# A change to a kernel

A Trainium2 kernel in raw Bass. Each change is traced through the code before it is run; then its result is given, and at the end why.

## The inputs

From the reference program:

~~~python
D_MODEL = 1024
BATCH = 1
SEQ = 512
DEPTH = 2
HEAD_DIM = 64
H_A = D_MODEL // HEAD_DIM
KV_A = 4
G_A = H_A // KV_A
WINDOW_A = 128
BLOCK_A = 128
H_B = D_MODEL // HEAD_DIM
DILATED_GROUPS = ((128, 1), (512, 4), (2048, 16))
N_GROUPS_B = len(DILATED_GROUPS)
BLOCK_B = 64
D_FF = -(-8 * D_MODEL // (3 * 256)) * 256
RMS_EPS = 1e-6
NEG = -1e30
DEPTH_2 = 1
CTX_LEN = 256
GRID_W = 64
H_M = 8
D_HM = 64
W_M = H_M * D_HM
H_R = 8
D_HR = 64
W_R = H_R * D_HR
MIX_W = W_M + W_R
W_LORA = 64
A_LORA = 64
G_LORA = 128
CONV_K = 3
CONV_CH = 2 * W_M + 3 * W_R
SECTION_WIDTHS = (W_M, W_M, W_R, W_R, W_R, W_M, W_M, 4 * H_M, W_LORA, W_LORA, A_LORA, G_LORA)
IN_COLS = sum(SECTION_WIDTHS)
SPLIT_POINTS = tuple(int(v) for v in np.cumsum(SECTION_WIDTHS)[:-1])
CHUNK = 64
N_GROUPS = 4
E_PER_GROUP = 8
N_EXPERTS = N_GROUPS * E_PER_GROUP
TOP_K_IN_GROUP = 2
D_EXPERT = 512
MOE_BLOCK = 256
ALPHA = (2.0 * DEPTH_2) ** 0.25
BETA = (8.0 * DEPTH_2) ** -0.25
DECAY_SCALE = math.exp(-0.5)
def setup_inputs(seed=0):
    out = dict(first_inputs(seed))
    for name, value in second_inputs(seed + 1).items():
        if name != "x":
            out[name + "_2"] = value
    return out
def setup_inputs(seed=0):
    import zlib
    import numpy as np
    out = dict(_drawn_inputs(seed))
    spreads = {}
    factors = {'norm_mix': 3.337,
     'sink_a': 21.344,
     'ctx_2': 3.955,
     'c_ctx_2': 3.542,
     'm_bias_i_2': 14.157,
     'm_bias_f_2': 2.698,
     'm_norm_w_2': 4.641,
     'r_kk_2': 138.409,
     'r_ka_2': 3.158,
     'r_norm_w_2': 4.119,
     'r_norm_b_2': 19.394,
     'ln2_b_2': 2.823,
     'rt_g_b_2': 19.681,
     'rt_e_b_2': 14.563}
    for name, (base, spread) in spreads.items():
        noise = np.random.default_rng([zlib.crc32(name.encode()), seed]).standard_normal(out[name].shape)
        drawn = base * np.exp(spread * noise) if base else spread * noise
        out[name] = jnp.asarray(drawn.astype(out[name].dtype))
    for name, factor in factors.items():
        out[name] = (out[name] * factor).astype(out[name].dtype)
    return out
~~~

## The kernel

This version passes the check below. Parts that the changes do not touch are left out, as marked.

~~~python
from contextlib import ExitStack
import numpy as np
import concourse.bass as bass
from concourse import mybir
F32 = mybir.dt.float32
F32R = mybir.dt.float32r
U32 = mybir.dt.uint32
FLAG = mybir.dt.bfloat16
ALU = mybir.AluOpType
ACT = mybir.ActivationFunctionType
AX = mybir.AxisListType
P = 128
D = 1024
DC = D // P
T = 512
TT = T // P
DH = 64
HEADS = 16
D_FF = -(-8 * D // (3 * 256)) * 256
FC = D_FF // P
BLOCKS = 16
UNIT = BLOCKS * P
RING = 4
EPS = 1e-6
FAR = 1e33
U_QKV_A = 12 * DC // BLOCKS
U_OUT = DC * DC // BLOCKS
U_GATE_UP = FC
# ... lines 29 to 35 stand in the diff
        self.hi_ready, self.lo_ready = hi_ready, lo_ready
        self.at, self.split, self.whole_units = 0, 0, 0
    def arrived(self, pe, j, i):
        n = self.at + i
        pe.wait_ge(self.loaded[n % RING], 16 * (j + (n // RING + 1)))
        return self.ring[n % RING]
    def write_hi(self, act, j, i):
        n = self.at + i
        act.wait_ge(self.loaded[n % RING], 16 * (j + (n // RING + 1)))
        if n >= 2:
            act.wait_ge(self.used, j * RING + (n - 1))
        act.copy(self.hi[n % 2][:, :], self.ring[n % RING][:, :]).then_inc(self.hi_ready, 1)
    def write_hi_by(self, dve, i):
        n = self.at + i
        dve.wait_ge(self.loaded[n % RING], 16 * (n // RING + 1))
        dve.wait_ge(self.used, n - 1)
        dve.tensor_copy(self.hi[n % 2][:, :], self.ring[n % RING][:, :]).then_inc(self.hi_ready, 1)
    def write_lo(self, pool, j, i):
        n = self.at + i
        pool.wait_ge(self.hi_ready, j * RING + (self.split_at(n) + 1))
        pool.tensor_tensor(self.lo[n % RING][:, :], self.ring[n % RING][:, :],
                           self.hi[n % 2][:, :].bitcast(F32), ALU.subtract).then_inc(self.lo_ready, 1)
    def split_at(self, n):
        return n - self.whole_units
    def end(self, units, ahead=0):
        self.at += units
        self.split = ahead
    def parts(self, pe, j, i):
        n = self.at + i
        pe.wait_ge(self.lo_ready, j * RING + (self.split_at(n) + 1))
        return self.hi[n % 2], self.lo[n % RING]
    def halves(self, i):
        n = self.at + i
        return self.hi[n % 2], self.lo[n % RING]
    def load(self, sp, n):
        sp.dma_start(self.ring[n % RING][:, :], self.stream[n]).then_inc(self.loaded[n % RING], 16)
    def feed(self, sp, units, ahead=RING, first=0, rounds=0, between=None):
        def one(j, i):
            n = self.at + i
            sp.wait_ge(self.used, j * RING + (n + 1))
            sp.dma_start(self.ring[n % RING][:, :], self.stream[j * RING + (n + RING)]).then_inc(
                self.loaded[n % RING], 16)
# ... lines 78 to 91 left out
def over(eng, count, step, body, least=2):
    whole = count // step if count // step >= least else 0
    if whole:
        with eng.Fori(0, whole) as j:
# ... lines 96 to 103 left out
class Core:
    def __init__(self, nc):
        self.nc, self.retired = nc, []
    def semaphores(self, name, names):
        fresh = [self.nc.alloc_semaphore(f"{name}_{n}") for n in names]
        if self.retired:
            self.nc.clear_and_free_semaphores(self.retired)
        self.retired = fresh
        return fresh
class Normed:
    NAMES = ("h_hi_ready", "h_lo_ready", "summed", "mean_ready", "root_ready", "rstd_ready", "turned", "columns_ready")
    def __init__(self, ctx, nc, c, x, h, gain, name, columns=0, fresh=False):
        self.c, self.x, self.h, self.gain, self.columns, self.fresh = c, x, h, gain, columns, fresh
        self.squares = ctx.enter_context(nc.sbuf_tensor(f"{name}_squares", [P, 2, T], F32)) if fresh else None
    def names(self):
        return self.NAMES + (Squares.NAMES if self.fresh else ())
    def use(self, semaphores):
        n = len(self.NAMES)
        (self.h_hi_ready, self.h_lo_ready, self.summed, self.mean_ready, self.root_ready, self.rstd_ready, self.turned,
         self.columns_ready) = semaphores[:n]
        if self.fresh:
            self.sq = Squares(self.c, self.x, self.squares, semaphores[n:n + 2])
        return semaphores[len(self.names()):]
    def gain_of(self, k):
        return self.c.cols[:, self.gain + k:self.gain + k + 1]
    def scalar(self, act, k):
        if self.fresh:
# ... lines 131 to 135 left out
    def vector(self, dve, between=None):
        c = self.c
        for k in range(DC):
            dve.wait_ge(self.h_hi_ready, k + 1)
            dve.scalar_tensor_tensor(out=self.h[1][:, k, :], in0=self.x[:, k, :], scalar=self.gain_of(k), in1=self.h[0][:, k, :].bitcast(F32),
                                     op0=ALU.mult, op1=ALU.subtract).then_inc(self.h_lo_ready, 1)
            if k == 6 and not self.fresh:
                self.mean(dve)
        if self.fresh:
            between(dve)
            for k in range(DC):
                self.sq.add(dve, k)
            self.mean(dve)
        dve.wait_ge(self.root_ready, 1)
        dve.reciprocal(c.rstd[:, :], c.rstd[:, :]).then_inc(self.rstd_ready, 1)
        dve.wait_ge(self.rstd_ready, 1)
        if self.columns and not self.fresh:
            self.take_columns(dve)
# ... lines 154 to 162 left out
    def tensor(self, pe):
        if self.fresh:
# ... lines 165 to 173 left out
class Squares:
    NAMES = ("squared", "added_up")
# ... lines 176 to 190 left out
def ffn_stage(nc, c, w, h, x, gain, name, next_gain=None, ahead=1, rows=()):
    with ExitStack() as ctx:
        def sb(n, shape, dt=F32):
            return ctx.enter_context(nc.sbuf_tensor(f"{name}_{n}", shape, dt))
        hidden = sb("hidden_hi", [P, FC, T], F32R), sb("hidden_lo", [P, FC, T], F32R)
        silu, whole = sb("silu", [P, 2, T]), sb("whole", [P, 2, T])
        normed, squares_of = Normed(ctx, nc, c, x, h, gain, name), sb("squares", [P, 2, T])
# ... lines 198 to 202 left out
        gate_done, silu_ready, whole_ready, hidden_hi_ready, hidden_ready, down_done, added = normed.use(rest)
        bank = c.bank
        units = U_GATE_UP + U_DOWN
        with nc.Block() as block:
# ... lines 207 to 218 left out
            def _(pool):
                over(pool, units - w.split + ahead, RING, lambda j, i: w.write_lo(pool, j, w.split + i))
            @block.tensor
            def _(pe):
                def gate_up(first, j, i):
                    unit = w.parts(pe, j, first + i)
                    if first + i >= 2:
                        pe.wait_ge(whole_ready, j * RING + (first + i - 1))
                    for half in range(2):
                        for k in range(DC):
# ... lines 229 to 231 left out
                            m = product(pe, bank[2 * (i % 2) + half][:, :], [part[:, b:b + P] for part in unit],
# ... lines 233 to 239 left out
                for m_ in range(DC):
                    if m_ >= 2:
                        pe.wait_ge(added, m_ - 1)
                    for k in range(FC):
                        b = m_ * FC + k
                        if b % BLOCKS == 0:
                            unit = w.parts(pe, 0, FC + b // BLOCKS)
# ... lines 247 to 249 left out
                        m = product(pe, bank[4 + m_ % 2][:, :], [part[:, q:q + P] for part in unit],
# ... lines 251 to 253 left out
                        elif k == FC - 1:
# ... lines 255 to 261 left out
            def _(act):
                for k in range(DC):
                    normed.scalar(act, k)
                w.write_hi(act, 0, 1)
                normed.root(act)
                def one(j, i):
                    act.wait_ge(gated, j * RING + (i + 1))
                    act.activation(silu[:, i % 2, :], silu[:, i % 2, :], ACT.Silu).then_inc(silu_ready, 1)
                    w.write_hi(act, j, i + 2)
                    act.wait_ge(whole_ready, j * RING + (i + 1))
                    act.copy(hidden[0][:, j * RING + i, :], whole[:, i % 2, :]).then_inc(hidden_hi_ready, 1)
                over(act, FC, RING, one)
                at = FC + 2
                for m_ in range(DC):
                    until = min(units + ahead, FC + (FC * (m_ + 1) - 1) // BLOCKS + 2)
                    for n in range(at, until):
                        w.write_hi(act, 0, n)
# ... lines 279 to 282 left out
            def _(dve):
                normed.vector(dve)
                def one(j, i):
# ... lines 286 to 293 left out
                    dve.tensor_tensor(hidden[1][:, j * RING + i, :], whole[:, i % 2, :], hidden[0][:, j * RING + i, :].bitcast(F32),
                                      ALU.subtract).then_inc(hidden_ready, 1)
# ... lines 296 to 315 left out
class ContextNorm:
    NAMES = ("ctx_summed", "ctx_mean_ready", "ctx_centered", "ctx_squared", "ctx_square_summed", "ctx_var_ready", "ctx_root_ready",
             "ctx_rstd_ready", "ctx_scaled", "ctx_placed", "ctx_hi_ready", "ctx_lo_ready", "ctx_stored")
    def __init__(self, c, src, parts, rows, scale, shift, kept):
        self.c, self.src, self.parts, self.rows, self.scale, self.shift, self.kept = c, src, parts, rows, scale, shift, kept
        self.squares = parts[1][:, :, :].bitcast(F32)
    def use(self, semaphores):
        (self.summed, self.mean_ready, self.centered, self.squared, self.square_summed, self.var_ready, self.root_ready, self.rstd_ready,
         self.scaled, self.placed, self.hi_ready, self.lo_ready, self.stored) = semaphores
    def store(self, sp):
        sp.wait_ge(self.hi_ready, DC)
        sp.dma_start(self.kept[0], self.parts[0][:, :, :].bitcast(F32)).then_inc(self.stored, 16)
        sp.wait_ge(self.lo_ready, DC)
# ... lines 329 to 338 left out
    def center(self, dve):
# ... lines 340 to 342 left out
        for k in range(DC):
            dve.tensor_tensor(self.src[:, k, :], self.src[:, k, :], self.rows[:, 0, :], ALU.subtract).then_inc(self.centered, 1)
# ... lines 345 to 353 left out
    def low(self, dve):
        for k in range(DC):
            dve.wait_ge(self.hi_ready, k + 1)
            dve.tensor_tensor(self.parts[1][:, k, :], self.src[:, k, :], self.parts[0][:, k, :].bitcast(F32), ALU.subtract).then_inc(self.lo_ready, 1)
# ... lines 358 to 364 left out
    def place(self, act):
        for k in range(DC):
            act.wait_ge(self.scaled, k + 1)
            act.activation(self.src[:, k, :], self.src[:, k, :], ACT.Identity, bias=self.shift(k), scale=self.scale(k)).then_inc(self.placed, 1)
            if k >= 1:
                self.high(act, k - 1)
        self.high(act, DC - 1)
    def high(self, act, k):
        act.wait_ge(self.placed, k + 1)
        act.copy(self.parts[0][:, k, :], self.src[:, k, :]).then_inc(self.hi_ready, 1)
def out_stage(nc, c, w, o, parts, x, name, kept=None, context=None):
    BANKS = 7 if context else 8
    with ExitStack() as ctx:
        chunk_done, added, o_hi_ready, o_ready, x_back, squared, added_up, *more = c.semaphores(
            name, ("chunk_done", "added", "o_hi_ready", "o_ready", "x_back", "squared", "added_up") + (ContextNorm.NAMES if context else ()))
        sq = Squares(c, x, ctx.enter_context(nc.sbuf_tensor(f"{name}_squares", [P, 2, T], F32)), (squared, added_up))
        bank = c.bank
        if context:
            context.use(more)
        with nc.Block() as block:
# ... lines 385 to 397 left out
            def _(pool):
                for n in range(w.split, U_OUT):
                    w.write_lo(pool, 0, n)
            @block.scalar
            def _(act):
                for k in range(DC):
                    act.copy(parts[0][:, k, :], o[:, k, :]).then_inc(o_hi_ready, 1)
                w.write_hi(act, 0, 1)
                if context:
                    context.square(act)
                w.write_hi(act, 0, 2)
                w.write_hi(act, 0, 3)
                for m_ in range(DC):
# ... lines 411 to 414 left out
                    if m_ == 6:
                        w.write_hi(act, 0, U_OUT)
# ... lines 417 to 419 left out
            def _(pe):
                for m_ in range(DC):
                    if m_ % 2 == 0:
                        unit = w.parts(pe, 0, m_ // 2)
                    if m_ >= BANKS:
                        pe.wait_ge(added, m_ - BANKS + 1)
                    for k in range(DC):
# ... lines 427 to 429 left out
                        m = product(pe, bank[m_ % BANKS][:, :], [part[:, b:b + P] for part in unit], [part[:, k, :] for part in parts],
                                    k == 0, k == DC - 1)
                    m.then_inc((chunk_done, w.used)[m_ % 2], 1)
# ... lines 433 to 437 left out
            def _(dve):
                for k in range(DC):
                    dve.wait_ge(o_hi_ready, k + 1)
                    dve.tensor_tensor(parts[1][:, k, :], o[:, k, :], parts[0][:, k, :].bitcast(F32), ALU.subtract).then_inc(o_ready, 1)
                if context:
                    context.center(dve)
                if kept is not None:
                    dve.wait_ge(x_back, 16)
                for m_ in range(DC):
                    if m_ % 2 == 0:
                        dve.wait_ge(chunk_done, m_ // 2 + 1)
                    else:
                        dve.wait_ge(w.used, w.at + m_ // 2 + 1)
                    dve.tensor_tensor(x[:, m_, :], x[:, m_, :], bank[m_ % BANKS][:, :], ALU.add).then_inc(added, 1)
                    if m_ >= 1:
                        sq.add(dve, m_ - 1)
                    if m_ == 6:
                        dve.wait_ge(w.lo_ready, w.split_at(w.at + U_OUT))
                        w.write_lo(dve, 0, U_OUT)
                    if context and m_ == 3:
                        context.scale_rows(dve)
                    if context and m_ == 4:
                        context.low(dve)
                sq.add(dve, DC - 1)
    w.end(U_OUT, 1)
def project_a_stage(nc, c, w, h, x, x_of, ident, gain, q, k_, v, scale, constants):
    KVC = 2
    bank = c.bank
# ... lines 466 to 473 stand in the diff
                for k in range(DC):
                    sp.dma_start(x[:, k, :], x_of[:, k, :]).then_inc(c.x_loaded[k], 16)
                w.load(sp, 1)
                sp.dma_start(c.ident[:, :], ident).then_inc(c.ident_loaded, 16)
                for n in range(2, RING):
                    w.load(sp, n)
                sp.dma_start(scale[0], scale[1]).then_inc(scale_loaded, 16)
                for to, of in constants:
                    sp.dma_start(to, of).then_inc(constants_loaded, 16)
                w.feed(sp, U_QKV_A)
# ... lines 484 to 489 stand in the diff
            def _(pe):
# ... lines 491 to 497 stand in the diff
                    if m_ == 5:
                        pe.wait_ge(c.ident_loaded, 16)
                        normed.turn(pe)
                    if m_ >= 4:
                        pe.wait_ge(copied, m_ - 3)
                    for k in range(DC):
                        if m_ == 0:
                            pe.wait_ge(normed.h_lo_ready, k + 1)
                        b = (m_ % 2 * DC + k) * P
                        m = product(pe, bank[m_ % 4][:, :], [part[:, b:b + P] for part in unit], [part[:, k, :] for part in h],
                                    k == 0, k == DC - 1)
                    m.then_inc((chunk_done, w.used)[m_ % 2], 1)
                unit = w.parts(pe, 0, U_QKV_A - 1)
                pe.wait_ge(normed.columns_ready, 1)
                for t in range(TT):
                    for k in range(DC):
                        m = product(pe, bank[4 + t][:, 0:2 * P], [part[:, k, t * P:(t + 1) * P] for part in h],
                                    [part[:, 2 * k * P:2 * (k + 1) * P] for part in unit], k == 0, k == DC - 1)
# ... lines 516 to 524 stand in the diff
                    normed.sq.square(act, k)
                normed.root(act)
                for n in range(2, U_QKV_A):
# ... lines 528 to 535 stand in the diff
                        normed.take_columns(dve)
                    if m_ % 2 == 0:
                        dve.wait_ge(chunk_done, m_ // 2 + 1)
                    else:
                        dve.wait_ge(w.used, w.at + m_ // 2 + 1)
                    if m_ < DC:
                        dve.scalar_tensor_tensor(out=q[:, m_, :], in0=bank[m_ % 4][:, :], scalar=scale[0][:, m_:m_ + 1], in1=c.rstd[:, :],
                                                 op0=ALU.mult, op1=ALU.mult).then_inc(copied, 1)
                    else:
                        dve.tensor_tensor(k_[:, m_ - DC, :], bank[m_ % 4][:, :], c.rstd[:, :], ALU.mult).then_inc(copied, 1)
                for t in range(TT):
                    if t < TT - 1:
                        dve.wait_ge(v_done, t + 1)
                    else:
                        dve.wait_ge(w.used, w.at + U_QKV_A)
                    dve.tensor_scalar(v[:, t, :], bank[4 + t][:, 0:2 * P], c.rstd_columns[:, 0, t:t + 1], None, ALU.mult).then_inc(v_copied, 1)
    w.end(U_QKV_A)
ADA_TILES = 4
ADA_WIDE = P // ADA_TILES
class Modulation:
    NAMES = ("cleared", "spread_ready", "pick_ready", "rows_turned", "strips_added", "mod_ready", "mod1_ready")
    def __init__(self, ctx, nc, c, w, cond, bias, mod, mod1):
        def sb(n, shape):
            return ctx.enter_context(nc.sbuf_tensor(f"ada_{n}", shape, F32))
        self.c, self.w, self.cond, self.bias, self.mod, self.mod1 = c, w, cond, bias, mod, mod1
        self.n_out = 6 * DC
        self.groups = U_ADA // 2
        self.spread, self.pick, self.rows = sb("spread", [P, DC, ADA_WIDE]), sb("pick", [P, ADA_WIDE]), sb("rows", [P, self.n_out * P])
    def use(self, semaphores):
        self.cleared, self.spread_ready, self.pick_ready, self.rows_turned, self.strips_added, self.mod_ready, self.mod1_ready = semaphores
# ... lines 566 to 570 left out
    def tensor(self, pe, n):
# ... lines 572 to 575 left out
        unit = self.w.arrived(pe, 0, n)
        for q in range(ADA_TILES):
            m = pe.matmul(self.c.bank[7][q * ADA_WIDE:(q + 1) * ADA_WIDE, :], self.spread[:, n % 2 * ADA_TILES + q, :], unit[:, q * T:(q + 1) * T],
# ... lines 579 to 603 left out
def attention_stage(nc, c, w, items, name, sink, project=None, modulation=None):
# ... lines 605 to 610 left out
    with ExitStack() as ctx:
        def sb(n, shape):
            return ctx.enter_context(nc.sbuf_tensor(f"{name}_{n}", shape, F32))
# ... lines 614 to 621 left out
        if modulation:
            modulation.use(more)
# ... lines 624 to 636 left out
        def PT_parts(i, half):
            at, parts = 0, []
            for place in PT(i, half):
                wide = min(place.shape[-1], items[i].keys - at)
                parts.append((place, at, wide))
                at += wide
            return parts
# ... lines 644 to 652 left out
        with nc.Block() as block:
# ... lines 654 to 661 left out
            if project:
                @block.gpsimd
                def _(pool):
                    for n in range(w.split, project.units):
                        w.write_lo(pool, 0, n)
            @block.tensor
            def _(pe):
                def pair_chunk(pair, j, ks=range(DC)):
                    n = pair * per + j
                    if ks[0] == 0:
# ... lines 672 to 674 left out
                        w.parts(pe, 0, n // 2)
                    unit = w.halves(n // 2)
                    for k in ks:
                        b = (n % 2 * DC + k) * P
                        m = product(pe, project.bank_of(pair, j), [part[:, b:b + P] for part in unit],
# ... lines 680 to 694 left out
                def values(i):
# ... lines 696 to 699 left out
                    for n, parts in enumerate(it.values):
                        for half, (value, t, first, last) in enumerate(parts):
# ... lines 702 to 706 left out
                for i in range(N + LAG + 1):
                    chunks = chunks_after(i)
                    if i < N:
# ... lines 710 to 712 left out
                        for n, parts in enumerate(it.scores):
                            if project and i % in_pair == 0:
                                pe.wait_ge(pair_chunk_copied, i // in_pair * per + 2 * n + 2)
                            for half, to, lhs, rhs, at in parts:
# ... lines 717 to 736 left out
            def _(dve):
# ... lines 738 to 757 left out
                for i in range(N + LAG + 1):
                    if i < N:
# ... lines 760 to 768 left out
                        if sink is not None:
                            at = it.heads[0]
                            dve.tensor_tensor(sunk[:, i, :], sink[:, at:it.heads[1] + 1:it.heads[1] - at], top[:, i, :],
                                              ALU.subtract).then_inc(sink_shifted, 1)
# ... lines 773 to 785 left out
                    if i == N + 1:
                        if project:
                            dve.wait_ge(w.lo_ready, w.split_at(w.at + project.units))
# ... lines 789 to 796 left out
            def _(act):
# ... lines 798 to 805 left out
                for i in range(N + LAG):
# ... lines 807 to 818 left out
                    if i >= LAG:
                        if i - LAG >= 1:
                            act.wait_ge(out_done, i - LAG)
                        for half in HALVES:
                            act.wait_ge(turned, 2 * (i - LAG) + half + 1)
                            for place, at, wide in PT_parts(i - LAG, half):
                                copied = act.copy(probT[:, half, at:at + wide], place[:, 0:wide])
                            copied.then_inc(probT_ready, 1)
# ... lines 827 to 869 left out
class ProjectB:
# ... lines 871 to 875 left out
    def copy(self, eng, w, pair, j, done, copied):
        n = pair * self.chunks + j
        if n % 2 == 0:
            eng.wait_ge(done, n // 2 + 1)
        else:
            eng.wait_ge(w.used, w.at + n // 2 + 1)
        src, dst, rstd = self.bank_of(pair, j), self.qk[pair % 2][:, j, :], self.c.rstd[:, :]
        if j != 1:
            src, rstd = (v.rearrange("p (i r) -> p r i", r=4) for v in (src, rstd))
            dst = dst.rearrange("p (r i) -> p r i", r=4)
        if j % 2 == 0:
            eng.scalar_tensor_tensor(out=dst, in0=src, scalar=self.scale[:, pair:pair + 1], in1=rstd, op0=ALU.mult, op1=ALU.mult).then_inc(copied, 1)
        else:
            eng.tensor_tensor(dst, src, rstd, ALU.mult).then_inc(copied, 1)
def values_b_stage(nc, c, w, h, x, gain, v, dist, constants):
    with ExitStack() as ctx:
        normed = Normed(ctx, nc, c, x, h, gain, "v_b", columns=2)
        whole_dist = ctx.enter_context(nc.sbuf_tensor("whole_dist", [P, TT, WIDE_B], F32))
        copied_act, copied_dve, dist_loaded, dist_ready, constants_loaded = normed.use(c.semaphores(
# ... lines 895 to 897 left out
        with nc.Block() as block:
            @block.sync
            def _(sp):
                sp.dma_start(whole_dist[:, :, :], dist[1]).then_inc(dist_loaded, 16)
                for to, of in constants:
                    sp.dma_start(to, of).then_inc(constants_loaded, 16)
                w.feed(sp, U_V_B)
                sp.wait_ge(constants_loaded, 16 * len(constants))
# ... lines 906 to 910 left out
            def _(pe):
                normed.tensor(pe)
                for n in range(6):
# ... lines 914 to 920 left out
                    for k in range(DC):
                        if k % 4 == 0:
                            unit = w.parts(pe, 0, 2 * n + k // 4)
# ... lines 924 to 933 left out
            def _(act):
# ... lines 935 to 938 left out
                for n in range(6):
# ... lines 940 to 948 left out
                    if n == 2:
                        act.wait_ge(dist_loaded, 16)
                        act.copy(dist[0], whole_dist[:, :, :]).then_inc(dist_ready, 1)
# ... lines 952 to 963 left out
CTX = 256
# ... lines 965 to 975 left out
U_IN_COLUMNS = 14
# ... lines 977 to 983 left out
class Entry:
    NAMES = ("zeroed", "mean_ready", "floor_ready", "power_ready", "power_root_ready", "x_scale_ready", "centered", "squared", "square_summed", "power_turned",
# ... lines 986 to 991 left out
    def use(self, semaphores):
        (self.zeroed, self.mean_ready, self.floor_ready, self.power_ready, self.power_root_ready, self.x_scale_ready, self.centered, self.squared,
         self.square_summed, self.power_turned, self.var_ready, self.var_root_ready, self.scale_ready, self.scaled, self.placed, self.h_hi_ready, self.h_lo_ready,
         self.x_ready, self.loaded, self.stored) = semaphores
    def load(self, sp):
        for to, of in self.loads:
            sp.dma_start(to, of).then_inc(self.loaded, 16)
# ... lines 999 to 1001 left out
    def finish(self, sp):
        sp.wait_ge(self.loaded, 16 * len(self.loads))
# ... lines 1004 to 1012 left out
    def scalar(self, act, between):
# ... lines 1014 to 1023 left out
        for k in range(DC):
# ... lines 1025 to 1027 left out
            act.copy(self.h[0][k][:, CTX:TA], self.z[:, k, :]).then_inc(self.h_hi_ready, 1)
# ... lines 1029 to 1036 left out
    def vector(self, dve, w):
        c = self.c
        dve.tensor_scalar(self.mean, c.bank[7], 1.0 / D, None, ALU.mult).then_inc(self.mean_ready, 1)
        dve.wait_ge(self.mean_ready, 1)
        for k in range(DC):
            dve.scalar_tensor_tensor(out=self.z[:, k, :], in0=self.x[:, k, :], scalar=self.gain(k), in1=self.mean, op0=ALU.mult,
                                     op1=ALU.subtract).then_inc(self.centered, 1)
        dve.tensor_scalar(self.floor, c.bank[6], LN_EPS / D, LN_EPS * EPS, ALU.mult, ALU.add).then_inc(self.floor_ready, 1)
        dve.tensor_scalar(self.x_scale, c.bank[6], 1.0 / D, EPS, ALU.mult, ALU.add).then_inc(self.power_ready, 1)
        w.write_lo(dve, 0, 0)
        dve.wait_ge(self.floor_ready, 1)
        dve.wait_ge(self.square_summed, DC)
        dve.scalar_tensor_tensor(out=self.z_scale, in0=c.bank[4], scalar=1.0 / D, in1=self.floor, op0=ALU.mult, op1=ALU.add).then_inc(self.var_ready, 1)
        dve.wait_ge(self.var_root_ready, 1)
        dve.reciprocal(self.z_scale, self.z_scale).then_inc(self.scale_ready, 1)
        dve.wait_ge(self.scale_ready, 1)
        dve.wait_ge(self.centered, DC)
        def low(k):
            dve.wait_ge(self.h_hi_ready, k + 1)
            dve.tensor_tensor(self.h[1][k][:, CTX:TA], self.z[:, k, :], self.h[0][k][:, CTX:TA].bitcast(F32), ALU.subtract).then_inc(self.h_lo_ready, 1)
        for k in range(DC):
            dve.tensor_tensor(self.z[:, k, :], self.z[:, k, :], self.z_scale, ALU.mult).then_inc(self.scaled, 1)
            if k >= 2:
                low(k - 2)
        low(DC - 2)
        low(DC - 1)
        w.write_lo(dve, 0, 1)
        dve.wait_ge(self.power_root_ready, 1)
        dve.reciprocal(self.c.x_cols, self.c.x_cols).then_inc(self.x_scale_ready, 1)
        dve.wait_ge(self.x_scale_ready, 1)
        dve.tensor_scalar(self.c.x_cols, self.c.x_cols, ALPHA, None, ALU.mult).then_inc(self.x_scale_ready, 1)
ORDER = ([0, 1, 2, 3, 4, 5], [1, 0, 5, 4, 3, 2])
SIDE = (0, 32)
GR = 40
# ... lines 1071 to 1075 left out
def chain_of(eng, sem):
    count = [0]
    def step(ins, wait=True):
        ins.then_inc(sem, 1)
        count[0] += 1
        if wait:
            eng.wait_ge(sem, count[0])
# ... lines 1083 to 1085 left out
class Gates:
# ... lines 1087 to 1090 left out
        self.low, self.b, self.m, g.inter, self.reset = (buffer(n, i) for i, n in enumerate(("low", "bm", "m", "inter", "reset")))
        self.small = nc.alloc_sbuf_tensor_at("gates_small", [GR, 2, TAT], F32, offset=at + 4 * TA * 5)
        g.bm, g.rows = self.b, (self.low, self.reset, self.m)
    def use(self, semaphores):
        (self.dve_step, self.neg_ready, self.exp_ready, self.ln_ready, self.pre_ready, self.post_ready, self.turned, self.cleared) = semaphores
# ... lines 1096 to 1106 left out
    def begin(self, dve):
        self.step = chain_of(dve, self.dve_step)
        low, b, lf = self.of(self.low), self.of(self.b), self.u.lf[0:GR, :]
        dve.wait_ge(self.cleared, 6)
        self.step(dve.tensor_scalar(low, lf, 0.0, None, ALU.min))
        dve.scalar_tensor_tensor(out=b, in0=low, scalar=2.0, in1=lf, op0=ALU.mult, op1=ALU.subtract).then_inc(self.neg_ready, 1)
    def rates(self, dve):
        low = self.of(self.low)
# ... lines 1115 to 1127 left out
    def edges(self, dve):
        low, b, m = (self.of(x) for x in (self.low, self.b, self.m))
# ... lines 1130 to 1166 left out
def project_in_stage(nc, c, w, h, u, pads, entry, gates, constants):
    items = PROJECTED
    VALUE_BANKS = [c.bank[n] for n in (6, 7, 0, 1, 2, 3)]
    chunk_done, copied, convolved, v_copied_act, v_copied_dve, silu_done, ones_written, constants_loaded, blank, *rest = c.semaphores(
# ... lines 1171 to 1180 left out
    def complete(eng, n):
        if ends[n]:
            eng.wait_ge(w.used, w.at + n // 2 + 1)
        else:
            eng.wait_ge(chunk_done, sum(not e for e in ends[:n + 1]))
# ... lines 1186 to 1189 left out
    with nc.Block() as block:
        @block.sync
        def _(sp):
# ... lines 1193 to 1197 left out
            for to, of in constants:
                sp.dma_start(to, of).then_inc(constants_loaded, 16)
            sp.wait_ge(constants_loaded, 16 * len(constants))
# ... lines 1201 to 1210 left out
        def _(pe):
# ... lines 1212 to 1216 left out
            unit = w.parts(pe, 0, 0)
            pe.wait_ge(entry.loaded, 16 * len(entry.loads))
# ... lines 1219 to 1221 left out
            for k in range(DC):
                pe.wait_ge(entry.h_lo_ready, k + 1)
                for n in range(2):
                    mm = block(n, unit, k, lat(n), latent)
                    if k == DC - 1:
                        mm.then_inc(w.used if ends[n] else chunk_done, 1)
            for n, (kind, m) in enumerate(items):
                if n < 2:
                    continue
                if n % 2 == 0:
                    unit = w.parts(pe, 0, n // 2)
                if n == 3:
                    pe.wait_ge(entry.power_root_ready, 1)
                if n >= 4:
                    pe.wait_ge(copied, n - 3)
                parts = [(lat(n), latent)] + ([(con(n), context)] if kind == "conv" and not latent_only(m) else [])
# ... lines 1238 to 1240 left out
                mm.then_inc(w.used if ends[n] else chunk_done, 1)
            pe.wait_ge(copied, len(items) - 1)
            for k in range(DC):
                if k % 4 == 0:
                    unit = w.parts(pe, 0, U_IN_COLUMNS + k // 4)
# ... lines 1246 to 1250 left out
            pe.wait_ge(copied, len(items))
            gates.tensor(pe, c)
        @block.scalar
        def _(act):
# ... lines 1255 to 1261 left out
            act.wait_ge(entry.loaded, 16 * len(entry.loads))
# ... lines 1263 to 1356 left out
def gates_stage(nc, c, u, g, constants):
    cols_copied, spread, spread_copied, constants_loaded = c.semaphores("gates", ("cols_copied", "spread", "spread_copied", "constants_loaded"))
# ... lines 1359 to 1386 left out
def mlstm_stage(nc, c, u, g, hsum):
    with ExitStack() as ctx:
        def sb(n, shape):
            return ctx.enter_context(nc.sbuf_tensor(f"ml_{n}", shape, F32))
# ... lines 1391 to 1566 left out
def rwkv_prepare_stage(nc, c, u, r, f, rates_of, mask_loads, ident, begun):
    N = 2 * MC
    RB = 2
    with ExitStack() as ctx:
        def sb(n, shape):
            return ctx.enter_context(nc.sbuf_tensor(f"rp_{n}", shape, F32))
# ... lines 1573 to 1600 left out
        def halves(x):
            return x.rearrange("p (h j) t -> p h j t", h=2)
# ... lines 1603 to 1841 left out
def rwkv_stage(nc, c, r, f, masks, hsum, mixed, mo, room):
    with ExitStack() as ctx:
        def sb(n, shape, dt=F32):
            return ctx.enter_context(nc.sbuf_tensor(f"rw_{n}", shape, dt))
# ... lines 1846 to 1864 left out
        fresh = c.semaphores("rw", [f"{n}{d}" for n in names for d in both] + ["norm_step", "var_ready", "root_ready", "normed", "turned", "mixed",
                                                                               "x_taken", "root_inverted"])
        loaded = fresh[0:2], fresh[2:4]
# ... lines 1868 to 1870 left out
        norm_step, var_ready, root_ready, normed, turned, mixed_ready, x_taken, root_inverted = fresh[2 * len(names):]
# ... lines 1872 to 2335 left out
class HeadNorm:
    NAMES = ("hn_heads_ready", "hn_summed", "hn_centered", "hn_squared", "hn_square_summed", "hn_var_ready", "hn_root_ready", "hn_rstd_ready",
# ... lines 2338 to 2344 left out
    def use(self, semaphores):
        n = len(self.NAMES)
        (self.heads_ready, self.summed, self.centered, self.squared, self.square_summed, self.var_ready, self.root_ready, self.rstd_ready,
         self.gain_ready, self.spread, self.shift_ready, self.scaled, self.gained, self.mixed_ready, self.x_back) = semaphores[:n]
        return semaphores[n:]
# ... lines 2350 to 2366 left out
    def vector(self, dve):
        c = self.c
        for m in range(MC):
            dve.wait_ge(self.summed, m + 1)
            dve.scalar_tensor_tensor(out=self.y[m], in0=c.bank[6 + m % 2], scalar=-1.0 / DH, in1=self.y[m], op0=ALU.mult, op1=ALU.add).then_inc(self.centered, 1)
        dve.tensor_copy(self.heads.rearrange("p m (a q) -> p (m a) q", a=2),
                        c.ident[:, 0:P:16].unsqueeze(2).broadcast_to([P, 2 * MC, DH])).then_inc(self.heads_ready, 1)
        dve.wait_ge(self.square_summed, MC)
        dve.tensor_scalar(self.rstd[:, :], c.bank[5], 1.0 / DH, GN_EPS, ALU.mult, ALU.add).then_inc(self.var_ready, 1)
        for m in range(MC - 2):
            self.shift(dve, m)
        dve.wait_ge(self.root_ready, 1)
        dve.reciprocal(self.rstd[:, :], self.rstd[:, :]).then_inc(self.rstd_ready, 1)
        for m in range(MC - 2, MC):
            self.shift(dve, m)
        dve.wait_ge(self.centered, MC)
        for m in range(MC):
            dve.wait_ge(self.spread, m + 1)
            dve.tensor_tensor(self.y[m], self.y[m], c.bank[6 + m % 2], ALU.mult).then_inc(self.scaled, 1)
            dve.wait_ge(self.scaled, m + 1)
            dve.wait_ge(self.gain_ready, m + 1)
            dve.tensor_tensor(self.y[m], self.y[m], self.gain[:, m, :], ALU.mult).then_inc(self.gained, 1)
            dve.wait_ge(self.gained, m + 1)
            dve.wait_ge(self.shift_ready, m + 1)
            dve.tensor_tensor(self.y[m], self.y[m], self.bonus[:, m, :], ALU.add).then_inc(self.mixed_ready, 1)
# ... lines 2392 to 2402 left out
class RowNorm:
    NAMES = ("norm_step", "measured", "root_ready")
    def __init__(self, sb, steps):
        self.parts, self.stats, self.rstd, self.eps = sb("norm_parts", [P, 2, 6]), sb("norm_stats", [P, steps, 2]), sb("norm_rstd", [P, steps]), sb("norm_eps", [P, 1])
    def use(self, semaphores):
        self.norm_step, self.measured, self.root_ready = semaphores[:3]
        return semaphores[3:]
# ... lines 2410 to 2412 left out
    def vector(self, dve, n, src, mid, dst, scale, shift):
        for i in range(2):
            self.step(dve.bn_stats(self.parts[:, i, :], src[:, i * T:(i + 1) * T]), i == 1)
        dve.bn_aggr(self.stats[:, n, :], self.parts[:, :, :].rearrange("p i s -> p (i s)")).then_inc(self.measured, 1)
        dve.wait_ge(self.measured, n + 1)
        dve.scalar_tensor_tensor(out=mid, in0=src, scalar=self.stats[:, n, 0:1], in1=scale, op0=ALU.subtract, op1=ALU.mult)
        dve.wait_ge(self.root_ready, n + 1)
        self.step(dve.reciprocal(self.rstd[:, n:n + 1], self.rstd[:, n:n + 1]))
        return dve.scalar_tensor_tensor(out=dst, in0=mid, scalar=self.rstd[:, n:n + 1], in1=shift, op0=ALU.mult, op1=ALU.add)
# ... lines 2422 to 2425 left out
def route_stage(nc, c, w, o, x, kept, g, bonus, rows, hT, consts, loads, route, tokens, tail_loads, tail_loaded, tail_rows, pair_rows, out, places):
    NR = E_GROUPS + EXPERTS
    rt, rt_bias, iota, earlier, pairs = consts
    with ExitStack() as ctx:
        def sb(n, shape, dt=F32):
            return ctx.enter_context(nc.sbuf_tensor(f"rt_{n}", shape, dt))
        L, flags = sb("L", [P, TT, EXPERTS]), sb("flags", [P, 2, P], FLAG)
        normed, h = route.normed, route.tokens
# ... lines 2434 to 2438 left out
        turn_of, low, high = sb("turn_of", [P, 2, TT]), sb("low", [P, 2, TT]), sb("high", [P, 2, TT])
# ... lines 2440 to 2445 left out
        fresh = c.semaphores("route", list(RowNorm.NAMES) + list(HeadNorm.NAMES) + [
# ... lines 2447 to 2458 left out
        before, total = counts[:, 0:TT * EXPERTS], counts[:, TT * EXPERTS:]
        logits, SLOTS_AT = c.bank[2][:, 0:TT * NR], c.bank[1][:, 0:2 * P]
        TURN = c.wide[0], c.wide[2]
        with nc.Block() as block:
# ... lines 2463 to 2483 left out
            def _(pe):
                def tile(t, halves, first_k, last_k):
                    for k in range(first_k, last_k):
                        if k >= MC:
                            pe.wait_ge(head.mixed_ready, k - MC + 1)
                        unit = w.arrived(pe, 0, k // 2)
# ... lines 2490 to 2702 left out
class Tail:
# ... lines 2704 to 2740 left out
    def vector(self, dve):
        gate, scale, shift = self.rows
        def combine(t):
            low, high = slice(0, T), slice(T, D)
            first, second, x = self.both[t][:, 0, :], self.both[t][:, 1, :], self.x[:, t, :]
            dve.wait_ge(self.loaded[t], 16)
            dve.wait_ge(self.grown, t + 1)
            dve.scalar_tensor_tensor(out=x[:, high], in0=second[:, high], scalar=self.route.share[:, t, 1:2], in1=x[:, high],
                                     op0=ALU.mult, op1=ALU.add).then_inc(self.combined, 1)
            dve.wait_ge(self.shared, t + 1)
            dve.scalar_tensor_tensor(out=first[:, low], in0=second[:, low], scalar=self.route.share[:, t, 1:2], in1=first[:, low],
                                     op0=ALU.mult, op1=ALU.add).then_inc(self.combined, 1)
            dve.wait_ge(self.combined, 3 * t + 1)
            dve.tensor_tensor_reduce(x[:, high], x[:, high], first[:, high], 1.0, 0.0, ALU.add, ALU.add, self.sums[:, t, 1:2]).then_inc(self.summed, 1)
            dve.wait_ge(self.combined, 3 * t + 2)
            dve.tensor_tensor(first[:, low], first[:, low], gate[:, low], ALU.mult).then_inc(self.combined, 1)
            dve.wait_ge(self.combined, 3 * t + 3)
            dve.tensor_tensor_reduce(x[:, low], x[:, low], first[:, low], 1.0, 0.0, ALU.add, ALU.add, self.sums[:, t, 0:1]).then_inc(self.summed, 1)
            dve.wait_ge(self.summed, 2 * t + 2)
            dve.tensor_scalar(self.neg[:, t:t + 1], self.sums[:, t, 0:1], self.sums[:, t, 1:2], -1.0 / D, ALU.add, ALU.mult).then_inc(self.mean_ready, 1)
        def finish(t):
            y = self.both[t][:, 1, :]
            dve.wait_ge(self.mean_ready, t + 1)
            dve.scalar_tensor_tensor(out=y, in0=self.x[:, t, :], scalar=self.neg[:, t:t + 1], in1=scale, op0=ALU.add, op1=ALU.mult).then_inc(self.finished, 1)
            dve.wait_ge(self.root_ready, t + 1)
            dve.reciprocal(self.rstd[:, t:t + 1], self.rstd[:, t:t + 1]).then_inc(self.finished, 1)
            dve.wait_ge(self.finished, 2 * t + 2)
            for cols in [slice(0, D)] if t < TT - 1 else [slice(0, T), slice(T, D)]:
                dve.scalar_tensor_tensor(out=y[:, cols], in0=y[:, cols], scalar=self.rstd[:, t:t + 1], in1=shift[:, cols],
                                         op0=ALU.mult, op1=ALU.add).then_inc(self.placed, 1)
        for t in range(TT):
            combine(t)
            if t >= 1:
                finish(t - 1)
        finish(TT - 1)
# ... lines 2776 to 2954 left out
    def vector(dve):
        dve.memset(tail.eps[:, :], LN_EPS)
        dve.memset(begun[:, 1:2], 0.0).then_inc(high_read, 1)
        dve.wait_ge(rows_loaded, 16 * 3)
        def x_part(e, s):
            dve.wait_ge(x_hi_ready, e + (s + 1))
            dve.tensor_tensor(x_lo[s % 2][:, :], XT[:, :], x_hi[s % 2][:, :].bitcast(F32), ALU.subtract).then_inc(x_ready, 1)
        def step(e, j2, s):
            if 1 <= s < EXPERTS:
                for n in range(2):
                    lo(dve, e, down_at(s - 1, n))
            if s < EXPERTS:
                dve.wait_ge(silu_ready, e + (s + 1))
                dve.wait_ge(unit_used, U_EXPERT * e + (gate_up_at(s, 3) + 1))
                dve.tensor_tensor(hidden[:, :], silu[:, :], UP[:, :], ALU.mult).then_inc(hidden_ready, 1)
            if s < EXPERTS - 1:
                lo(dve, e, gate_up_at(s + 1, 0))
                x_part(e, s + 1)
                lo(dve, e, gate_up_at(s + 1, 1))
                lo(dve, e, gate_up_at(s + 1, 2))
            elif s == EXPERTS - 1:
                for n in range(2):
                    lo(dve, e, down_at(s, n))
            if s >= 1:
                g = s - 1
                dve.wait_ge(unit_used, U_EXPERT * e + (down_at(g, 1) + 1))
                dve.wait_ge(scattered[g % 2], 8 * e + 16 * (g // 2 + 1))
                dve.tensor_tensor(results[:, g % 2, T:D], DOWN[1][:, :], tail_rows[0][:, T:D], ALU.mult).then_inc(high_read, 1)
            if s < EXPERTS - 1:
                lo(dve, e, gate_up_at(s + 1, 3))
            if s < EXPERTS:
                dve.wait_ge(h_hi_ready, e + (s + 1))
                dve.tensor_tensor(h_lo[:, :], HT[:, :], h_hi[:, :].bitcast(F32), ALU.subtract).then_inc(h_ready, 1)
        with dve.Fori(0, rounds_of(dve)) as r:
            x_part(EXPERTS * r, 0)
            for n in range(2, 4):
                lo(dve, EXPERTS * r, n)
            steps(dve, r, step)
            for n in range(2):
                lo(dve, EXPERTS * r + EXPERTS, n)
        tail.vector(dve)
# ... lines 2996 to 2999 left out
def load_stage(nc, pairs, name):
    done = nc.alloc_semaphore(name)
# ... lines 3002 to 3009 left out
def second_block(nc, c, w, a, x, mod, mod1, mod_rows, ctx_parts, out, upto, dump):
    with ExitStack() as block_ctx:
        def sb(n, shape, dt=F32):
            return block_ctx.enter_context(nc.sbuf_tensor(n, shape, dt))
# ... lines 3014 to 3017 left out
        route.normed = nc.alloc_sbuf_tensor_at("y2", [P, TT, D], F32, offset=kept_at)
# ... lines 3019 to 3021 left out
        def at(part, which=0, plus=False):
            return lambda k: (mod1 if plus else mod)[:, part * DC + k, which:which + 1]
        with ExitStack() as mixer_ctx:
            def sm(n, shape, dt=F32):
                return mixer_ctx.enter_context(nc.sbuf_tensor(n, shape, dt))
# ... lines 3027 to 3041 left out
            with ExitStack() as in_ctx:
                def si(n, shape, dt=F32):
                    return in_ctx.enter_context(nc.sbuf_tensor(n, shape, dt))
# ... lines 3045 to 3050 left out
                with ExitStack() as m_ctx:
                    def smm(n, shape, dt=F32):
                        return m_ctx.enter_context(nc.sbuf_tensor(n, shape, dt))
# ... lines 3054 to 3058 left out
                    with ExitStack() as p_ctx:
                        def sp_(n, shape, dt=F32):
                            return p_ctx.enter_context(nc.sbuf_tensor(n, shape, dt))
# ... lines 3062 to 3136 left out
def first_block(nc, c, w, a, x, mod, mod1, mod_rows, ctx_parts, upto, dump):
    with ExitStack() as first:
        h = tuple(first.enter_context(nc.sbuf_tensor(n, [P, DC, T], F32R)) for n in ("h_hi", "h_lo"))
        w.hi = [first.enter_context(nc.sbuf_tensor(f"unit_hi{i}", [P, UNIT], F32R)) for i in range(2)]
        c.rstd, c.squares = (first.enter_context(nc.sbuf_tensor(n, [P, T], F32)) for n in ("rstd", "squares"))
        c.rstd_columns = first.enter_context(nc.sbuf_tensor("rstd_columns", [P, 4, TT], F32))
        with ExitStack() as layer:
            def sl(n, shape):
                return layer.enter_context(nc.sbuf_tensor(n, shape, F32))
# ... lines 3146 to 3154 left out
            parts = [layer.enter_context(nc.sbuf_tensor(f"ctx_{n}", [P, DC, CTX], F32R)) for n in ("hi", "lo")]
            context = ContextNorm(c, ctx_in, parts, layer.enter_context(nc.sbuf_tensor("ctx_rows", [P, 3, CTX], F32)),
# ... lines 3157 to 3165 left out
        with ExitStack() as layer:
            def sl(n, shape, dt=F32):
                return layer.enter_context(nc.sbuf_tensor(n, shape, dt))
# ... lines 3169 to 3182 left out
def program(nc, a, out, upto=99, dump=None):
    with ExitStack() as ctx:
        def sb(n, shape, dt=F32):
            return ctx.enter_context(nc.sbuf_tensor(n, shape, dt))
        c = Core(nc)
        ring, lo = [], []
# ... lines 3189 to 3193 left out
        c.wide = [ctx.enter_context(nc.psum_tensor(f"wide{i}", [P, 1024], F32)) for i in range(4)]
# ... lines 3195 to 3202 left out
        w = Weights(ring, a["weights"], [nc.alloc_semaphore(f"loaded{i}") for i in range(RING)],
                    nc.alloc_semaphore("used"), nc.alloc_semaphore("unit_hi_ready"), nc.alloc_semaphore("unit_lo_ready"), units)
# ... lines 3205 to 3292 left out
def mixer_constants():
# ... lines 3294 to 3299 left out
    before = [i[:, None] < i[None, :], i[:, None] > i[None, :]]
# ... lines 3301 to 3308 left out
    for k in range(LEVELS - 1):
        in_block = i[:, None] >> (k + 1) == i[None, :] >> (k + 1)
        high, low = i[:, None] >> k & 1, i[None, :] >> k & 1
# ... lines 3312 to 3368 left out
~~~

## The check

Each version is built for the chip and then run in the instruction-level simulator with its race detector on. The run must end, and the outputs must be finite and agree with the reference within bounds. A version can fail by a data race, a semaphore race, a deadlock, NaN or inf, wrong values, a read of memory that it has not written, or a refusal by the build. The simulator fills memory that was never written with NaN and refuses most reads of bytes that still belong to an earlier tile.

## Change 1, to the kernel above

~~~diff
--- before.py
+++ after.py
@@ -29,7 +29,7 @@
 U_DOWN = FC * DC // BLOCKS
 U_V_B = 3 * DC * DC // BLOCKS
 U_QK_B = 3
-WARM_UP = 24
+WARM_UP = 19
 class Weights:
     def __init__(self, ring, stream, loaded, used, hi_ready, lo_ready, units):
         self.ring, self.stream, self.loaded, self.used, self.units = ring, stream, loaded, used, units
@@ -466,8 +466,10 @@
     with ExitStack() as ctx:
         normed = Normed(ctx, nc, c, x, h, gain, "proj_a", columns=1, fresh=True)
         fresh = c.semaphores("proj_a", normed.names() + ("chunk_done", "copied", "v_done", "v_copied", "scale_loaded",
-                                                        "constants_loaded"))
-        chunk_done, copied, v_done, v_copied, scale_loaded, constants_loaded = normed.use(fresh)
+                                                        "constants_loaded", "half_hi_ready", "half_lo_ready"))
+        chunk_done, copied, v_done, v_copied, scale_loaded, constants_loaded, half_hi_ready, half_lo_ready = normed.use(fresh)
+        first_hi, first_lo = w.halves(0)
+        first_unit, low, high = w.ring[0], slice(0, UNIT // 2), slice(UNIT // 2, UNIT)
         with nc.Block() as block:
             @block.sync
             def _(sp):
@@ -484,6 +486,9 @@
                 sp.wait_ge(constants_loaded, 16 * len(constants))
             @block.gpsimd
             def _(pool):
+                pool.wait_ge(w.hi_ready, 1)
+                pool.wait_ge(half_lo_ready, 1)
+                pool.tensor_tensor(first_lo[:, high], first_unit[:, high], first_hi[:, high].bitcast(F32), ALU.subtract).then_inc(w.lo_ready, 1)
                 for n in range(2, U_QKV_A):
                     w.write_lo(pool, 0, n)
             @block.tensor
@@ -491,7 +496,12 @@
                 for n in range(WARM_UP):
                     pe.matmul(bank[7][:, 0:P], c.ones[:, :], c.ones[:, :], start=True, stop=True)
                 for m_ in range(DC + KVC):
-                    if m_ % 2 == 0:
+                    if m_ == 0:
+                        pe.wait_ge(half_lo_ready, 1)
+                        unit = w.halves(0)
+                    elif m_ == 1:
+                        unit = w.parts(pe, 0, 0)
+                    elif m_ % 2 == 0:
                         unit = w.parts(pe, 0, m_ // 2)
                     if m_ == 3:
                         normed.tensor(pe)
@@ -516,9 +526,12 @@
                     m.then_inc(v_done if t < TT - 1 else w.used, 1)
             @block.scalar
             def _(act):
-                w.write_hi(act, 0, 0)
+                act.wait_ge(w.loaded[0], 16)
+                act.copy(first_hi[:, low], first_unit[:, low]).then_inc(half_hi_ready, 1)
                 act.wait_ge(c.cols_loaded, 16)
                 for k in range(DC):
+                    if k == 2:
+                        act.copy(first_hi[:, high], first_unit[:, high]).then_inc(w.hi_ready, 1)
                     normed.scalar(act, k)
                 w.write_hi(act, 0, 1)
                 for k in range(DC):
@@ -528,8 +541,12 @@
                     w.write_hi(act, 0, n)
             @block.vector
             def _(dve):
-                w.write_lo(dve, 0, 0)
-                normed.vector(dve, lambda eng: w.write_lo(eng, 0, 1))
+                dve.wait_ge(half_hi_ready, 1)
+                dve.tensor_tensor(first_lo[:, low], first_unit[:, low], first_hi[:, low].bitcast(F32), ALU.subtract).then_inc(half_lo_ready, 1)
+                def second_low(eng):
+                    eng.wait_ge(w.lo_ready, 1)
+                    w.write_lo(eng, 0, 1)
+                normed.vector(dve, second_low)
                 dve.wait_ge(scale_loaded, 16)
                 for m_ in range(DC + KVC):
                     if m_ == 4:
~~~

### Trace

1. The diff, hunk by hunk.
- `WARM_UP` goes from 24 to 19: the number of matmuls into `bank[7][:, 0:P]`.
- Two new semaphores, `half_hi_ready` and `half_lo_ready`. The names `first_hi`, `first_lo`, `first_unit`, `low` and `high` cover `w.hi[0]`, `w.lo[0]`, `w.ring[0]` and two column slices.
- Pool gains one subtraction on the `high` columns, incrementing `w.lo_ready`.
- PE waits `half_lo_ready` before chunk 0 and takes `w.parts(pe, 0, 0)` before chunk 1.
- Activation splits its copy of unit 0: `low` at the start, `high` at k == 2.
- Vector makes only the `low` columns of `lo[0]`, and waits `w.lo_ready` >= 1 before unit 1.

2. Unpacking and slices. `normed.names()` gives 8 + 2 names because `fresh=True`. `use` takes 8, then 2 for `Squares`, and returns the rest. The rest is now 6 + 2 = 8, and the left side has 8 names in the same order. `UNIT` is 16 * 128 = 2048, so `low` is 0:1024 and `high` is 1024:2048. The bare index of ring holds if `w.at` is 0. `w.load(sp, 1)` in this stage uses absolute indices and `Weights` starts with `at = 0`, so `halves(0)` is `hi[0]`, `lo[0]`, and it matches `w.ring[0]`.

3. Who loads unit 0? The sync queue of this stage loads 1, 2 and 3. The issue of unit 0 is in a line left out. The old `write_hi(act, 0, 0)` waited `loaded[0]` >= 16, and the new `act.wait_ge(w.loaded[0], 16)` is the same wait and value. The next increment of `loaded[0]` is unit 4, sent by `feed` after `used` >= 1, so no other increment can meet the wait.

4. Which columns does PE read in chunk 0? `b = (m_ % 2 * DC + k) * P`. For m_ = 0, k = 0 starts at 0 and k = 7 at 896, ending at 1024: exactly `low`. For m_ = 1 the range is 1024 to 2048: exactly `high`. For chunk 0, `half_lo_ready` >= 1 follows Vector's subtraction, which followed `half_hi_ready` >= 1, hence Activation's low copy. Both operands of chunk 0 are written. The activations are covered by `h_lo_ready` >= k + 1 as before.

5. Chunk 1. `parts(pe, 0, 0)` waits `lo_ready` >= 0 + 1 (`split_at(0)` is 0 in the first stage). The first increment must be Pool's high half. Pool waited `hi_ready` >= 1, whose first increment is Activation's high copy at k == 2. Could Vector's `write_lo(eng, 0, 1)` supply that 1 instead? No: `second_low` first runs `eng.wait_ge(w.lo_ready, 1)`, so Vector's increment makes it 2. Could Pool's unit 2 supply it? It sits after the high half on Pool and needs `hi_ready` >= 3.

6. Could Pool's unit 2 raise the count to 2 before Vector's unit 1, letting m_ = 2 read stale `lo[1]`? `hi_ready` 3 comes from Activation's `write_hi` of unit 2, issued after `normed.root(act)`. The root needs the mean, which Vector makes in `self.mean(dve)` after `between(dve)` and the eight `sq.add`. The bodies of `root` and `mean` are left out, but their place behind `between` is unchanged. PE's own part gives another order: unit 2's high copy needs `used` >= 1, and the sums from `normed.tensor(pe)` come at m_ == 3, after m_ == 2 has waited `lo_ready` >= 2. At that moment Pool's unit 2 cannot have run if the mean needs those sums. The order therefore stands where it did.

7. Overwrites of `hi[0]`. Activation's unit 2 waits `used` >= 1, raised when chunk 1 ends. Readers of `hi[0]` are Vector low (finished before chunk 0 through `half_lo_ready`), Pool high (finished before chunk 1 through `lo_ready`), and PE itself. The Trainium skill says matmuls complete in program order, so `used` 1 covers chunk 0 as well. All are behind it.

8. Overwrites of `ring[0]` and `lo[0]`. `feed` reloads `ring[0]` after `used` >= 1. Its readers under the name `ring[0]` are the two Activation copies and the two subtractions; PE waited both before chunk 1, and each subtraction waited for its copy. `lo[0]` is rewritten as unit 4 by Pool, after `hi_ready` >= 5, whose copy waited `used` >= 3. Closed.

9. Concurrent use of one tensor. Activation writes `hi[0]` at 1024:2048 while Vector and PE read 0:1024, and Pool writes `lo[0]` at 1024:2048 while PE reads 0:1024. In bytes per partition these are 0..4095 against 4096..8191: disjoint. Vector and Pool writes to `lo[0]` are disjoint too, and Pool also waits `half_lo_ready`.

10. Is there a cycle? Vector in `second_low` needs Pool's high half. Pool needs `hi_ready` 1 from Activation, after `normed.scalar` for k = 0 and 1, and `half_lo_ready`, which Vector issued first. Vector's `h_hi_ready` loop needs Activation for k = 0..7, which passes the k == 2 copy with no new wait. Then `write_lo` of unit 1 needs `hi_ready` 2 from `write_hi(act, 0, 1)`, placed before the `square` calls that may depend on `sq.add`. PE waits chunk 0 on Vector's first instruction, chunk 1 on Pool, chunk 2 on Vector's unit 1. None of these waits on PE: `used` is first needed at unit 2, when chunk 1 can finish. The first lines of `normed.scalar` are left out, but they ran before `between` already, with Vector at the same point of its loop. No cycle is found in the printed lines.

11. Legality. Pool's three operands are SBUF tensors of the same kind as in `write_lo`; none is PSUM. The slices keep all 128 partitions, starting together, so Vector's two inputs share a quadrant. `first_hi[:, high].bitcast(F32)` has the form of the existing `h[0][:, k, :].bitcast(F32)`. Writes go to `first_hi` and `first_lo` in the dtypes used before.

12. Counts carried on. `hi_ready` still gets one increment per unit: the high half for unit 0, then 1, 2 and on. `lo_ready` gets Pool 1, Vector 2, Pool 3 and on. The totals for the stages after `w.end(U_QKV_A)` are unchanged. The half semaphores are each raised once, waited at 1, and cleared only after the block. Two more semaphores against the 256 on the core, of which some are reserved: the total cannot be formed, but this stage's 18 names are fewer than several later stages take.

13. Warm-up. Five fewer writes to `bank[7]`, each with start and stop. The later products use banks 0..3 and 4..7 with `start` at k == 0, so no result depends on the number.

14. Weighing. No fault was found. The riskiest new access is PE's read of the high columns in chunk 1 after a `lo_ready` shared by Pool and Vector; it is closed by `eng.wait_ge(w.lo_ready, 1)` in `second_low`, which makes Pool's half the only possible first increment. The forecast is a pass, with the left-out bodies of `scalar`, `root` and `mean` as the remaining doubt.

Verdict before the run: it passes the check (chance of passing: 92 in 100).

### Result

The version passed the check. It also gave the right result on a Trainium2 chip.

## Why change 1 passed

A near version failed with a semaphore race:

~~~text
SemaphoreRace: DVE (I-581) increments semaphore 106:unit_lo_ready from 1 to 2 and is not ordered after PE (I-176)'s wait for it >= 1, which can be met by Pool (I-112) (incremented it to 1) and also by this update: on hardware the wait may pass after either.
~~~

From that version to this one:

~~~diff
--- before.py
+++ after.py
@@ -544,5 +544,8 @@
                 dve.wait_ge(half_hi_ready, 1)
                 dve.tensor_tensor(first_lo[:, low], first_unit[:, low], first_hi[:, low].bitcast(F32), ALU.subtract).then_inc(half_lo_ready, 1)
-                normed.vector(dve, lambda eng: w.write_lo(eng, 0, 1))
+                def second_low(eng):
+                    eng.wait_ge(w.lo_ready, 1)
+                    w.write_lo(eng, 0, 1)
+                normed.vector(dve, second_low)
                 dve.wait_ge(scale_loaded, 16)
                 for m_ in range(DC + KVC):
~~~

The weak spot is the shared count `w.lo_ready`. Before chunk 1, PE runs `unit = w.parts(pe, 0, 0)`, a wait for `lo_ready` >= 1 that must mean Pool's subtraction on the `high` columns of unit 0. Vector raises the same semaphore in `w.write_lo(eng, 0, 1)`, and that call waits only for `hi_ready` >= 2. Activation supplies this value whether or not Pool has finished.

In this version `second_low` first runs `eng.wait_ge(w.lo_ready, 1)`. Vector's increment therefore follows Pool's, and only Pool can meet PE's wait.

The near version passed `lambda eng: w.write_lo(eng, 0, 1)` without that wait. Its message names exactly this: DVE's increment from 1 to 2 "is not ordered after PE (I-176)'s wait for it >= 1", which Pool (I-112) or DVE (I-581) could meet. The message states the deciding rule, that different increments must not be able to meet one wait; the code shows which ones could. Had Vector's come first, PE could have read `first_lo[:, high]` unwritten.

The low half has its own semaphore, `half_lo_ready`, raised once, and chunk 0 reads columns 0 to 1023 only.

The trace in hindsight. The forecast was right. Step 5 decided it: it asked whether Vector's `write_lo` could supply the first increment and closed that with the wait in `second_low`, the very line the near version lacks. Step 6 rests partly on the left-out bodies of `root` and `mean`, step 10 on that of `scalar`, and step 3 on the unseen issue of unit 0's load. The passing run settles the step 6 doubt about Pool's unit 2 overtaking Vector's unit 1, and the step 10 doubt about a cycle, for the simulator; the chip run gave the right result too.

To carry over. When a unit's work is moved to another engine that raises a semaphore already raised by a second engine, check each low wait on it: the second engine's increment must be ordered after the first's or after the wait itself, or either can meet the wait.
